# A change to a kernel

A Trainium2 kernel in Tile. Each change is traced through the code before it is run; then its result is given, and at the end why.

## The inputs

From the reference program:

~~~python
D_MODEL = 1024
BATCH = 1
SEQ = 1024
DEPTH = 1
CHUNK = 64
Q_BLOCK = 128
NORM_EPS = 1e-6
MLA_HEADS = 8
MLA_Q_RANK = 384
MLA_KV_RANK = 256
MLA_NOPE = 64
MLA_ROPE = 32
MLA_QK_DIM = MLA_NOPE + MLA_ROPE
MLA_V = 64
ROPE_THETA = 10000.0
FOX_HEADS = 8
FOX_HEAD_DIM = 64
FOX_WIDTH = FOX_HEADS * FOX_HEAD_DIM
SSM_HEADS = 16
SSM_HEAD_DIM = 64
SSM_INNER = SSM_HEADS * SSM_HEAD_DIM
SSM_GROUPS = 2
SSM_STATE = 128
SSM_CONV = 4
SSM_XBC = SSM_INNER + 2 * SSM_GROUPS * SSM_STATE
D_FF = 2816
FFN_CONV = 3
N_BRANCH = 3
MLA_OUT = MLA_HEADS * MLA_V
MLA_IN = MLA_Q_RANK + MLA_KV_RANK + MLA_ROPE
FOX_IN = 3 * FOX_WIDTH + FOX_HEADS
SSM_IN = SSM_INNER + SSM_XBC + SSM_HEADS
GATE_IN = N_BRANCH * D_MODEL
D_IN = MLA_IN + FOX_IN + SSM_IN + GATE_IN
kernel_name = "hybrid_mla_fox_ssd_gated_block"
~~~

The reference program's inputs, by name, type and shape:

~~~text
x: float32 [1, 1024, 1024]
positions: int32 [1, 1024]
norm_mix_g: float32 [1, 1024]
w_in: float32 [1, 1024, 7864]
b_gate: float32 [1, 3072]
mla_q_norm_g: float32 [1, 384]
mla_w_uq: float32 [1, 384, 768]
mla_kv_norm_g: float32 [1, 256]
mla_w_ukv: float32 [1, 256, 1024]
mla_q_gain: float32 [1, 96]
mla_k_gain: float32 [1, 96]
fox_q_gain: float32 [1, 64]
fox_k_gain: float32 [1, 64]
fox_b_f: float32 [1, 8]
ssm_conv_w: float32 [1, 4, 1536]
ssm_conv_b: float32 [1, 1536]
ssm_dt_bias: float32 [1, 16]
ssm_A_log: float32 [1, 16]
ssm_D: float32 [1, 16]
ssm_norm_g: float32 [1, 1024]
w_br_mla: float32 [1, 512, 1024]
w_br_fox: float32 [1, 512, 1024]
w_br_ssm: float32 [1, 1024, 1024]
w_out: float32 [1, 1024, 1024]
norm_ffn_g: float32 [1, 1024]
ffn_w_up: float32 [1, 1024, 5632]
ffn_conv_w: float32 [1, 3, 5632]
ffn_conv_b: float32 [1, 5632]
ffn_w_down: float32 [1, 2816, 1024]
~~~

## The kernel

This version passes the check below. Parts that the changes do not touch are left out, as marked.

~~~python
import math
from contextlib import ExitStack
import numpy as np
import concourse.bass as bass
import concourse.tile as tile
from concourse import mybir
from concourse.masks import make_identity
from concourse._compat import with_exitstack
F32 = mybir.dt.float32
F32R = mybir.dt.float32r
BF16 = mybir.dt.bfloat16
I32 = mybir.dt.int32
# ... lines 13 to 17 left out
P = 128
D = 1024
S = 1024
NT = S // P
# ... lines 22 to 29 left out
NFH = NFF // 2
# ... lines 31 to 33 left out
def block_kernel(ctx: ExitStack, tc: tile.TileContext, x, positions, norm_mix_g, w_in, b_gate,
# ... lines 35 to 39 left out
    V, A, G, T, SY = nc.vector, nc.scalar, nc.gpsimd, nc.tensor, nc.sync
    def TP(name, bufs, **kw):
        if kw.get("space") != DRAM:
            kw["reuse_waits"] = "tile"
        return tc.tile_pool(name=name, bufs=bufs, **kw)
# ... lines 45 to 71 left out
    wsum_d = scratch([NFH, P, 4, 512], "wsum_d")
# ... lines 73 to 79 left out
    G.affine_select(out=tri, in_=ones, compare_op=ALU.is_ge, fill=0.0, base=0,
                    pattern=[[1, P]], channel_multiplier=-1)
    strict = const([P, P], F32, "strict")
    G.affine_select(out=strict, in_=ones, compare_op=ALU.is_gt, fill=0.0, base=0,
                    pattern=[[-1, P]], channel_multiplier=1)
    mfox = const([P, P], BF16, "mfox")
    G.memset(mfox, 0.0)
    G.affine_select(out=mfox, in_=mfox, compare_op=ALU.is_ge, fill=NEG, base=0,
                    pattern=[[-1, P]], channel_multiplier=1)
# ... lines 89 to 101 left out
    def uid(s):
        cnt[0] += 1
        return f"{s}_{cnt[0]}"
# ... lines 105 to 127 left out
        for _ in range(3):
# ... lines 129 to 141 left out
        for _ in range(3):
# ... lines 143 to 161 left out
    def norm_root(spool, ss, on_pool=False, fix=lambda i: i):
        v = spool.tile([P, 1], F32, name=uid("nv"), tag="nv")
        fix(V.tensor_scalar(v, ss, 1.0 / D, EPS, op0=ALU.mult, op1=ALU.add))
# ... lines 165 to 193 left out
    pjp = ExitStack()
# ... lines 195 to 199 left out
    def rope_tables(rp):
        def rt():
            return rp.tile([P, NT, 16], F32, name=uid("rt"), tag="rt", bufs=8)
        def rts(a, m, b):
            o = rt()
            G.tensor_scalar(o, a, float(m), float(b), op0=ALU.mult, op1=ALU.add)
# ... lines 206 to 215 left out
        tc.keep_in_program_order(G.tensor_copy(pos_f, pos_i))
# ... lines 217 to 255 left out
        yield
        tc.keep_in_program_order(V.scalar_tensor_tensor(out=ra, in0=rc, scalar=-1.0, in1=rc, op0=ALU.mult, op1=ALU.max))
        tc.keep_in_program_order(A.activation(sin, rc, AF.Sin))
        tc.keep_in_program_order(A.activation(cos, ra, AF.Sin, bias=hpi, scale=-1.0))
    def columns(rp):
# ... lines 261 to 278 left out
        yield
# ... lines 280 to 285 left out
        for dst, srcs in ((pc_f1, (ffn_conv_w[:, 0, :], ffn_conv_w[:, 1, :])),
# ... lines 287 to 290 left out
            yield
# ... lines 292 to 296 left out
    pmla = ExitStack()
    chp = pmla.enter_context(TP("chp", 1, side="right"))
# ... lines 299 to 304 left out
    uqp = pmla.enter_context(TP("uqp", 1, side="right"))
    uqv = mla_w_uq[0].rearrange("(k p) c -> p k c", p=P)
    ukvv = mla_w_ukv[0].rearrange("(k p) c -> p k c", p=P)
    with ExitStack() as p0:
        mp = p0.enter_context(TP("mp0", 2))
        pa = ExitStack()
        ap_ = pa.enter_context(TP("ap", 2, side="right"))
        xts = []
        def load_x(t, fix=lambda i: i):
            xt = ap_.tile([P, D], F32, name=uid("xt"), tag="xt", bufs=3)
# ... lines 315 to 328 left out
        gmix = ap_.tile([P, D], F32, name="gmix", tag="gmix", bufs=1)
        row = ap_.tile([P, D], F32, name=uid("xn"), tag="xn")[0:1, :]
# ... lines 331 to 395 left out
        def compressed(t, p1, p2):
# ... lines 397 to 404 left out
            V.tensor_scalar(v[:, 0:1], ss[:, 0:1], 1.0 / 384, EPS, op0=ALU.mult, op1=ALU.add)
            V.tensor_scalar(v[:, 1:2], ss[:, 1:2], 1.0 / 256, EPS, op0=ALU.mult, op1=ALU.add)
# ... lines 407 to 427 left out
        def wsteps(pcs):
# ... lines 429 to 432 left out
            for hl, src in pcs:
# ... lines 434 to 436 left out
                if len(raws) > 6:
                    yield
                    one()
            while raws:
                yield
# ... lines 442 to 466 left out
        for t in range(NT):
# ... lines 468 to 470 left out
            if t == 1:
                next(tables)
            if t == 5:
                for _ in ustep:
                    pass
                step = wsteps([(parts(uk, k, c, 256), ukvv[:, k, c:c + 256])
                               for c in range(0, 1024, 256) for k in range(2)])
                next(step)
            if t == 6:
                next(tables, None)
                pa.close()
                ukp = pmla.enter_context(TP("ukp", 1, side="right"))
# ... lines 483 to 485 left out
                for _ in step:
                    pass
                vraws = []
                pvr = ExitStack()
                vrp = pvr.enter_context(TP("vrp", 1, side="right"))
# ... lines 491 to 497 left out
            if t >= 2:
                next(cols, None)
# ... lines 500 to 510 left out
            if 1 <= t <= 4:
                next(ustep, None)
                next(ustep, None)
    pw0 = ctx.enter_context(ExitStack())
# ... lines 515 to 520 left out
    pvr.close()
    with ExitStack() as pm:
# ... lines 523 to 528 left out
        def rope(eng, dst, src, c, s):
            a, b = src[:, :, 0:16], src[:, :, 16:32]
            t1, t2, t3, t4 = (mp.tile([P, 8, 16], F32, name=uid("rp"), tag=f"rp{i}", bufs=1) for i in range(4))
# ... lines 532 to 534 left out
            pin(eng.tensor_mul(t4, b, c))
            pin(eng.tensor_sub(dst[:, :, 0:16], t1, t2))
            pin(eng.tensor_add(dst[:, :, 16:32], t3, t4))
# ... lines 538 to 548 left out
        def kv_part(t, qn):
# ... lines 550 to 570 left out
            V.tensor_scalar(vq, ssq, 1.0 / 96, EPS, op0=ALU.mult, op1=ALU.add)
# ... lines 572 to 603 left out
        def pieces(h, l, srcs, shape):
            raws = []
            for i, (hs, ls, src) in enumerate(srcs):
# ... lines 607 to 609 left out
                if i > 0:
                    yield
                    split_here(*raws.pop(0))
            yield
# ... lines 614 to 624 left out
        def values():
            nonlocal step
            i = next(fxv)
            if i == NT:
                for _ in step:
                    pass
                vcols.append(v2)
            fox_values(i)
            next(step, None)
# ... lines 634 to 637 left out
        for t in range(NT):
# ... lines 639 to 647 left out
            next(step, None)
# ... lines 649 to 651 left out
            next(step, None)
# ... lines 653 to 661 left out
        for i in fxv:
            fox_values(i)
            next(step, None)
        for _ in step:
            pass
        units = 0
        def fx_bank():
            return acc("fx", "mv" if units % 3 == 2 else "mm")
# ... lines 670 to 675 left out
        for t in range(6):
# ... lines 677 to 680 left out
            units = t
            fx_head.append(fx_bank())
            fx_part(fx_head[t], t, 0, 4, lambda k: w0[0][:, k, :], lambda k: w0[1][:, k, :])
        units = 0
    pmla.close()
    pfl = ctx.enter_context(ExitStack())
    fpl = pfl.enter_context(TP("fill", 2, side="right"))
    w_first = [w0]
    for j in (2, 3):
        raw = fpl.tile([P, 2, 512], F32, name=uid("raw"), tag="wr")
        SY.dma_start(raw, w_inv[:, 2 * j:2 * j + 2, C_FQ:C_FQ + 512])
        w_first.append([fpl.tile([P, 2, 512], F32R, name=uid(n_), tag=n_) for n_ in ("wh", "wl")])
# ... lines 693 to 698 left out
    pf = ExitStack()
    fp = pf.enter_context(TP("fp", 1, side="right"))
# ... lines 701 to 705 left out
    yv, yn, e, rec, s_, s2, q_, mn = (ft(n) for n in ("yv", "yn", "e", "rec", "s_", "s2", "q_", "mn"))
# ... lines 707 to 711 left out
    V.tensor_mul(s_, e, rec)
    V.tensor_mul(s2, s_, s_)
    V.tensor_scalar_mul(q_, s2, 1.0 / 17)
    for c in (15, 13, 11, 9, 7, 5, 3):
        V.scalar_tensor_tensor(out=q_, in0=q_, scalar=1.0 / c, in1=s2, op0=ALU.add, op1=ALU.mult)
    V.scalar_tensor_tensor(out=q_, in0=q_, scalar=1.0, in1=s_, op0=ALU.add, op1=ALU.mult)
    V.tensor_scalar_max(mn[:, :, 8:24], yv[:, :, 8:24], 0.0)
    V.scalar_tensor_tensor(out=dt, in0=q_[:, :, 8:24], scalar=2.0, in1=mn[:, :, 8:24],
                           op0=ALU.mult, op1=ALU.add)
    lf = ft("lf", (P, NT, 8))
    V.tensor_scalar_min(mn[:, :, 0:8], yv[:, :, 0:8], 0.0)
    V.scalar_tensor_tensor(out=lf, in0=q_[:, :, 0:8], scalar=-2.0, in1=mn[:, :, 0:8],
                           op0=ALU.mult, op1=ALU.add)
    def gate_sums():
# ... lines 726 to 728 left out
        yield
# ... lines 730 to 738 left out
        yield
# ... lines 740 to 766 left out
        yield
# ... lines 768 to 777 left out
        yield
# ... lines 779 to 781 left out
        yield
        pt = tps([P, P])
        T.transpose(pt, cum, ident)
        ct = fp.tile([P, P], F32, name="ct", tag="ct")
        A.activation(ct, pt, AF.Copy)
        SY.dma_start(cum_d, ct)
    down_k, down_stores = iter(range(NFH)), []
# ... lines 789 to 808 stand in the diff
        kp = pin
        b = lambda hl, half, k: f32(hl[half][:, k:k + 2, :])
        stage = lambda: fpl.tile([P, 2, 512], F32, name=uid("Tf"), tag="t4", bufs=4)
        fine = lambda t, k, u: split_here(t[0][:, k:k + 2, :], t[1][:, k:k + 2, :], u)
        us = []
        for k in (0, 2):
            u = stage()
            us.append(u)
            kp(V.tensor_sub(u, b(hnl, 1, k + 4), b(hnl, 1, k)))
# ... lines 818 to 823 stand in the diff
            yield
        for i, k in enumerate((0, 2)):
            u = us[i]
            T4f.append(stage())
            kp(V.tensor_sub(T4f[-1], b(hnh, 0, k + 4), u))
            kp(V.tensor_add(T4f[-1], T4f[-1], b(hnl, 0, k + 4)))
# ... lines 830 to 832 left out
            yield
        for i in range(2):
            split_here(*T4p[i], T4f[i])
            yield
    gates = [(b, j) for b in (1, 0, 2) for j in range(NK)]
    GP = 1
    def gate_cols(b, j):
        return w_inv[:, :, C_G + b * D + j * P:C_G + b * D + j * P + P]
    def pair_gates(n):
        return gates[2 + 2 * (n - 6):4 + 2 * (n - 6)]
    def conv_raws(pool, tag):
        return [pool.tile([P, NK, P], F32, name=uid("wr"), tag=tag, bufs=2) for _ in range(2)]
    def conv_load(n, tiles):
# ... lines 846 to 849 left out
        for t, e in zip(tiles, srcs):
            SY.dma_start(t, e)
        return tiles
# ... lines 853 to 858 left out
    def conv_first():
        r = conv_load(0, conv_raws(fpl, "wr"))
        hl = lambda: [fpl.tile([P, NK, P], F32R, name=uid(n_), tag=n_) for n_ in ("wh", "wl")]
        yield
        S_ = [fpl.tile([P, NK, P], F32, name=uid("S"), tag="t4", bufs=4) for _ in range(2)]
        conv_sums(*r, *S_)
        yield
# ... lines 866 to 872 left out
        yield
# ... lines 874 to 876 left out
        def tile(self, shape, dt, name, tag):
            i = self.tags.setdefault(tag, len(self.tags))
            self.turn[tag] = j = 1 - self.turn.get(tag, 1)
            c0 = 16 * (2 * i + j)
            t = self.flat[:, c0:c0 + 16]
            return t if dt is F32 else t.bitcast(dt)
    with ExitStack() as px:
        xp = px.enter_context(TP("xp", 2))
        xs_ = Columns(small)
        def load_part(w, n, j, c0):
            if n == 0:
                raw = fpl.tile([P, 2, 512], F32, name=uid("raw"), tag="wr")
# ... lines 889 to 894 left out
            elif j < 2:
# ... lines 896 to 898 left out
            else:
                hl = [fpl.tile([P, 2, 512], F32R, name=uid(n_), tag=n_) for n_ in ("wh", "wl")]
# ... lines 901 to 914 left out
        def qk_pair(ps, ss):
            v = xs_.tile([P, 16], F32, name=uid("fv8"), tag="fv8")
            kp = pin
            kp(V.tensor_scalar(v, ss, 1.0 / 64, EPS, op0=ALU.mult, op1=ALU.add))
            r = xs_.tile([P, 16], F32, name=uid("fr8"), tag="fr8")
            rsqrt(xs_, r, v, 16, kp)
            for i, p in enumerate(ps):
# ... lines 922 to 924 left out
                yield qn
        def qk_out(qn, which, t):
# ... lines 927 to 930 left out
            sh = xp.tile([P, 4, P], F32R, name=uid("fsh"), tag="fsh")
            sl = xp.tile([P, 4, P], F32R, name=uid("fsl"), tag="fsl")
            A.activation(sh, pt, AF.Copy, scale=col)
            V.scalar_tensor_tensor(out=sl, in0=pt, scalar=col, in1=f32(sh), op0=ALU.mult, op1=ALU.subtract)
            for dst, st in zip(((fq_h, fq_l), (fk_h, fk_l))[which], (sh, sl)):
# ... lines 936 to 942 stand in the diff
        behind, parts_ = [], []
        rows4 = lambda hl, k0=0: tuple([e[:, k0 + k, :] for k in range(4)] for e in hl)
        halves = lambda hl: (lambda k: hl[0][:, k, :], lambda k: hl[1][:, k, :])
        pieces4 = lambda ps: (lambda k: ps[k // 2][0][:, k % 2, :], lambda k: ps[k // 2][1][:, k % 2, :])
        z11, z21 = (rows4((hnh[0], hnl[0]), k) for k in (0, 4))
# ... lines 948 to 968 left out
        def make_s2(p):
            r1 = z_raw(2 * p, 1, fpl, "wr", 2)
# ... lines 971 to 997 left out
        steps = []
        for name, make in (("S2", make_s2), ("S1", make_s1), ("S4", make_s4), ("S3", make_s3), ("22", make_22)):
            st_, fi_ = combo(name, make)
            for p in range(2):
                steps.append((st_, p))
                steps.append((fi_, p))
        todo = iter(steps)
        def prepare(n_):
            for _ in range(n_):
                e = next(todo, None)
                if e:
                    e[0](e[1])
        for n, (which, c0) in enumerate(chunks[:2]):
# ... lines 1011 to 1020 stand in the diff
                    parts_.pop(0)()
                p = fx_head[t] if units < 6 else fx_bank()
                fx_part(p, t, 4 if units < 6 else 0, NK, wh, wl)
                units += 1
                if len(behind) > 2:
                    qk_out(*behind.pop(0))
                if t % 2 == 0:
                    ss = xs_.tile([P, 16], F32, name=uid("fss"), tag="fss")
                    qk_sum(p, ss[:, 0:8])
                    p_even = p
# ... lines 1031 to 1037 stand in the diff
                        pass
                    pf.close()
                    t23 = pt23.enter_context(TP("t23", 1, side="right"))
# ... lines 1041 to 1047 stand in the diff
        T1_ = w0_tiles()
        T4p = [[fpl.tile([P, 2, 512], F32R, name=uid(n_), tag=n_) for n_ in ("wh", "wl")] for _ in range(2)]
        first_c = conv_first()
        zT1, zT2, zT3 = (rows4(e) for e in (T1_, T2_, T3_))
        zT4 = tuple([T4p[k // 2][i][:, k % 2, :] for k in range(4)] for i in range(2))
        X, Y, bank = [None] * 4, [None] * 4, [None] * 4
# ... lines 1054 to 1072 left out
        for q, (name, a, first, fn) in enumerate((
# ... lines 1074 to 1080 left out
            for t in range(4):
# ... lines 1082 to 1086 left out
                    g_ = wts(name)
                if first:
                    bank[t] = fx_bank()
                    units += 1
                z_product(bank[t], a, t, g_, first)
# ... lines 1092 to 1098 stand in the diff
                    next(first_c, None)
                next(token3, None)
                if q == 4 and t == 0:
                    bridge_raw = xp.tile([P, 2, 512], F32, name=uid("raw"), tag="raw", bufs=3).rearrange(
                        "p a (b c) -> p (a b) c", c=P)
# ... lines 1104 to 1109 left out
        for g in (token3, first_c):
            for _ in g:
                pass
        b_, j_ = gates[0]
        for half in range(2):
            p = fx_bank()
            units += 1
# ... lines 1117 to 1122 left out
            A.activation(g, p, AF.Tanh, bias=pc_g[:, 8 * b_ + j_:8 * b_ + j_ + 1], scale=0.5)
            SY.dma_start(g_d[b_][j_][:, 512 * half:512 * half + 512], g)
    pjp.close()
    def behind_(ins, other):
        tc.add_manual_dep(ins.ins, other.ins.name,
                          mybir.DependencyInfo(mybir.DependencyClass.NoSync, mybir.DependencyReason.DATA),
                          reason="behind")
        return ins
    def load_w(pool, src, nk=NK, behind=None):
# ... lines 1132 to 1135 left out
        i, _ = split(h, l, raw)
        if behind is not None:
            behind_(i, behind)
        return h, l
    with ExitStack() as pc_:
        cvp = pc_.enter_context(TP("cvp", 1))
        psp = pc_.enter_context(TP("psc", 1, space=PSUM))
        keepc = tc.keep_in_program_order
# ... lines 1144 to 1148 left out
        def c_hl():
            c_turn[0] += 1
            pool, bufs = (cvp, 1) if c_turn[0] % 3 == 0 else (fpl, 2)
# ... lines 1152 to 1169 left out
        def c_tmp(name, bufs=1):
            return cvp.tile([P, 512], F32, name=uid(name), tag=name, bufs=bufs)
        def conv(j, c):
            a = fpl.tile([P, S], F32, name=uid("ca"), tag="t4", bufs=4)
            A.activation(a, c, AF.Identity, bias=pc_g[:, 72 + j:73 + j], scale=pc_g[:, 60 + j:61 + j])
            for d in (1, 2, 3):
                w = pc_g[:, 24 + 12 * (3 - d) + j:25 + 12 * (3 - d) + j]
                V.scalar_tensor_tensor(out=a[:, d:], in0=c[:, :S - d], scalar=w, in1=a[:, d:],
                                       op0=ALU.mult, op1=ALU.add)
# ... lines 1179 to 1185 left out
        Xs = [c_tmp("X", 2) for _ in range(2)]
# ... lines 1187 to 1194 left out
        for n in range(last_n + 1):
            if n > 0:
                ri, rj = nxt
                if n < last_n:
                    nxt = conv_load(n + 1, conv_raws(*((cvp, "wr2") if n % 2 == 0 else (fpl, "wr"))))
                else:
                    raw_b = conv_raws(*((cvp, "wr2") if n % 2 == 0 else (fpl, "wr")))[0]
# ... lines 1202 to 1210 left out
            a0, b0, c0_, d0 = (c_bank() for _ in range(4))
# ... lines 1212 to 1232 left out
            cv = fpl.tile([P, S], F32, name=uid("cv"), tag="t4", bufs=4)
            if n < 6:
                A.activation(cg[:, 0:512], a0, AF.Copy)
            else:
                r0, r1 = (8 * b_ + j_ for b_, j_ in pair_gates(n))
# ... lines 1238 to 1245 left out
            else:
                A.activation(cg[:, 512:], cg[:, 512:], AF.Tanh, bias=pc_g[:, r0:r0 + 1], scale=0.5)
                A.activation(cv, cv, AF.Tanh, bias=pc_g[:, r1:r1 + 1], scale=0.5)
                for (b_, j_), t in zip(pair_gates(n), (cg, cv)):
                    SY.dma_start(g_d[b_][j_], t)
# ... lines 1251 to 1254 left out
        b_, j_ = gates[1]
        g = fpl.tile([P, S], F32, name=uid("gb"), tag="t4", bufs=4)
        for half in range(2):
# ... lines 1258 to 1264 left out
            A.activation(g[:, hs], p, AF.Tanh, bias=pc_g[:, 8 * b_ + j_:8 * b_ + j_ + 1], scale=0.5)
        SY.dma_start(g_d[b_][j_], g)
    pt23.close()
    order0.__exit__(None, None, None)
    psg = ctx.enter_context(ExitStack())
# ... lines 1270 to 1273 left out
    def later(us, fn, eng=None, cost=(0.0, 0.0), after=None):
        if sim[0] is not None:
            return sim[0].late(us, fn, eng, cost, after)
# ... lines 1277 to 1286 left out
    def force(h):
        if isinstance(h, Task):
            assert h.start is not None
        elif h is not None and any(e is h for e in queue):
            run_until(h[0])
    class Task:
        def __init__(self, eng, cost, fn, after=(), est=0.0, order=(9, 0), rings=(), name=None):
            self.eng, (self.pace, self.cost), self.fn = eng, cost, fn
            self.after, self.est, self.order, self.rings = [t for t in after if t is not None], est, order, rings
            self.name = name
            self.start = self.done = None
# ... lines 1298 to 1310 left out
    f_t4 = Ring(fpl, [P, S], F32, "t4", 4)
    f_wr, f_wh, f_wl = (Ring(fpl, [P, NK, P], d, n, 2) for n, d in (("wr", F32), ("wh", F32R), ("wl", F32R)))
    f_ps = [Ring(psf, [P, 512], F32, "mm", 1)]
    f_half = [0]
    def pin(ins):
        return ins if sim[0] is not None else tc.keep_in_program_order(ins)
    def fill_load(c0, now=False):
        raw, rl = f_wr.get()
        SY.dma_start(raw, w_inv[:, :, c0:c0 + P])
        h, _ = f_wh.get()
        l, _ = f_wl.get()
# ... lines 1322 to 1333 left out
    def all_fill():
        blocks = [(b, j, C_G + b * D + j * P) for b, j in gates[2 + 2 * GP:]]
        f_left[0] = 10.4 * len(blocks)
        nxt = fill_load(blocks[0][2], True)
        for n, (kind, j, c0) in enumerate(blocks):
# ... lines 1339 to 1341 left out
            yield [rl[0], f_t4.owner()]
            u, ul = f_t4.get()
            for half in range(2):
                f_half[0] += 1
                yield [f_ps[f_half[0] % len(f_ps)].owner()]
                ps, pl = f_ps[f_half[0] % len(f_ps)].get()
                hs = slice(512 * half, 512 * half + 512)
                for k in range(NK):
# ... lines 1350 to 1353 left out
                    if (k + 1) % grain[0] == 0 and k < NK - 1:
                        yield 0.65 * grain[0]
# ... lines 1356 to 1359 left out
                if half == 1:
                    ul[0] = later(wait + 2.0, lambda u=u, g=g_d[kind][j]: SY.dma_start(g, u), "D", (0.3, 5.0), [pl[0]])
                t_h = clk[0]
                yield 0.65 * grain[0]
                for _ in range(4):
                    if sim[0] is None and len(f_ps) == 1 and clk[0] - t_h < 1.5 + 0.65 * grain[0]:
                        yield 0.0
# ... lines 1367 to 1370 left out
    def advance(gen):
        c = next(gen, None)
        while isinstance(c, list):
            for h in c:
                force(h)
            c = next(gen, None)
# ... lines 1377 to 1386 left out
    def merge(streams, fill_us):
# ... lines 1388 to 1391 left out
        while st:
            s_ = min(st, key=prog)
            if s_[0] is fill and s_[2] >= s_[1] - 0.65:
                owed[0] -= s_[2]
                st.remove(s_)
                continue
            if held:
                v = [e for e in st if e[0] in tp_next]
                if v and prog(v[0]) <= prog(s_) + 0.15:
                    s_ = v[0]
                else:
                    flush()
            c = advance(s_[0])
            if c == 0.0:
                rest = [e for e in st if e is not s_ and not (e[0] is fill and e[2] >= e[1] - 0.65)]
                if rest:
                    s_ = min(rest, key=prog)
                    c = advance(s_[0])
            if c is None:
                st.remove(s_)
            else:
                s_[2] += c
    class Head:
        pass
# ... lines 1416 to 1444 left out
    class Sim:
# ... lines 1446 to 1455 left out
        def add(self, t):
            left = [d for d in t.after if d.start is None]
            t.left = len(left)
            for d in left:
                self.waits.setdefault(id(d), []).append(t)
            if t.eng != "P" and not left:
                self.ready[t.eng].append(t)
            return t
        def late(self, us, fn, eng, cost, after):
            self.count += 1
            est = self.now.start + us if after is None else 0.0
            return self.add(Task(eng, cost, fn, after or (), est, (5, self.count)))
        def est(self, t):
            if t.left:
                return None
            e = max([t.est] + [d.done + LATE for d in t.after])
            for r, _ in t.rings:
# ... lines 1473 to 1502 left out
        def fill_ready(self):
            while self.gen is not None:
                if any(h is not None and isinstance(h, Task) and h.start is None for h in self.blocked):
                    return None
                e = max([0.0] + [h.done + LATE for h in self.blocked if isinstance(h, Task)])
# ... lines 1508 to 1511 left out
        def fill_step(self, start):
            t = Task("P", (0.0, 0.0), lambda: None)
# ... lines 1514 to 1519 left out
            while True:
                c_ = next(self.gen, None)
# ... lines 1522 to 1524 left out
                if isinstance(c_, list):
                    self.blocked = [h for h in c_ if h is not None]
                    if any(isinstance(h, Task) and (h.start is None or h.done + LATE > start) for h in self.blocked):
                        if self.now.pace:
                            pass
# ... lines 1530 to 1535 left out
        def pick_pe(self):
# ... lines 1537 to 1546 left out
            if self.gen is not None and not any(isinstance(h, Task) and h.start is None for h in self.blocked):
                fe = max([f] + [h.done + LATE for h in self.blocked if isinstance(h, Task)])
            if t0 is not None:
                behind = self.used < self.total * min(1.0, self.worked / self.work) + self.lead
                if fe is None or (fe > t0 + 0.02 if behind else t0 < fe + SLACK):
# ... lines 1552 to 1556 left out
        def run(self, more):
            while True:
# ... lines 1559 to 1570 left out
                st, _, e, x = min(c, key=lambda k: k[:2])
# ... lines 1572 to 1574 left out
                elif x[1] is None:
# ... lines 1576 to 1583 left out
            return
    class Rel:
        def __init__(self, bufs):
            self.bufs, self.rel = bufs, []
    def cost_s(jp, n=3):
# ... lines 1589 to 1594 stand in the diff
        atp = pt__.enter_context(TP("atp", 2))
        psp = pt__.enter_context(TP("psa", 1, space=PSUM))
        PM, TH = 8, 4
        o_acc = psp.tile([P, 2, 256], F32, name="o", tag="o")
        r_s, r_tp, r_o, r_pm, r_th = Rel(2), Rel(2), Rel(2), Rel(PM), Rel(TH)
# ... lines 1600 to 1605 left out
        class Row:
            pass
        def row_tasks(sm, hd, i, last_t, seq):
            o, n = heads[hd], i + 1
            r = Row()
# ... lines 1611 to 1614 left out
            def chunk(ci):
# ... lines 1616 to 1628 left out
                return Task("P", (c, c + 0.17), fn, (), loaded_at[hd] if ci == 0 else 0.0, (3, seq),
# ... lines 1630 to 1639 left out
            m = Task("V", (d - 0.09, d), f_max, [ss[-1]], 0.0, (2, seq))
            d = 0.35 + 0.000835 * cols
            e = Task("A", (d - 0.115, d), f_exp, [m], 0.0, (2, seq), [(r_pm, last_t)])
            rc = Task("V", (0.07, 0.16), lambda: V.reciprocal(r.rs[:, 1:2], r.rs[:, 0:1]), [e], 0.0, (1, seq))
            d = 0.27 + 0.00084 * cols
            r.norm = Task("G", (d - 0.025, d), lambda: G.tensor_scalar(r.p[:, 0:cols], r.p[:, 0:cols], r.rs[:, 1:2], 0.0,
                                                                      op0=ALU.mult, op1=ALU.add), [rc], 0.0, (1, seq))
            ss[0].rings = [(r_s, e)]
            for t in (*ss, m, e, rc, r.norm):
                sm.add(t)
            sm.streams["S"] += ss
            r.first, r.last = ss[0], ss[-1]
            return r
        def unit_tasks(sm, hd, jp, seq):
            o = heads[hd]
            rows_, ts = [], []
            half = o_acc[:, jp % 2, :]
            n = jp + 1
            t_objs = [Task("P", (0, 0), None, (), 0.0, (2, seq)) for _ in range(n)]
            for i in (2 * jp, 2 * jp + 1):
                rows_.append(row_tasks(sm, hd, i, t_objs[-1], 2 * seq + i % 2))
# ... lines 1661 to 1667 left out
            st = Row()
            o1 = Task("A", (0.27, 0.38), f_o1, (), 0.0, (0, seq))
            o2 = Task("V", (0.33, 0.41), f_o2, [o1], 0.0, (0, seq))
            for kp in range(n):
# ... lines 1672 to 1675 left out
                x = Row()
# ... lines 1677 to 1698 left out
                t.fn, t.after = f_t, [r.norm for r in rows_]
# ... lines 1700 to 1702 left out
                h = Task("A", (d - 0.11, d), f_h, [t], 0.0, (1, seq))
                d = 0.12 + 0.00108 * off
                l = Task("V", (d - 0.09, d), f_l, [h], 0.0, (0, seq))
                c = 0.48 if full else 0.42
                v = Task("P", (c, c + 0.17), f_v, [l], 0.0, (0, seq), [(r_o, o2)] if kp == 0 else ())
                h.rings = [(r_th, v)]
                t.rings = [(r_tp, l)]
                for y in (t, h, l, v):
                    sm.add(y)
                sm.streams["T"].append(t)
                sm.streams["V"].append(v)
            o1.after = [v]
            for y in (o1, o2):
                sm.add(y)
            return rows_, v
        with tc.manual_schedule(engines={mybir.EngineType.PE, mybir.EngineType.Activation, mybir.EngineType.DVE,
                                         mybir.EngineType.Pool}):
            work = 227.0
            sm = Sim(fill, 86, work, 2.0)
            sim[0] = sm
            ends = {}
            def head(hd, at):
                heads[hd] = load_head(atp, *names[hd])
                load_values(atp, heads[hd])
                loaded_at[hd] = at
            def make(hd):
                for jp in range(4):
                    rows_, v = unit_tasks(sm, hd, jp, 4 * hd + jp)
                    ends[hd] = (rows_[-1].last, v)
                if hd + 2 < 16:
                    s_, v_ = ends[hd]
                    sm.add(Task("D", (0.3, 0.3), lambda hd=hd: head(hd + 2, sm.now.start + 8.0), [s_, v_], 0.0, (0, hd)))
            made = [0]
            def more(q=None):
# ... lines 1737 to 1742 stand in the diff
            more()
# ... lines 1744 to 1749 stand in the diff
    scaled = [None]
    ys_stores = []
    pfr = ExitStack()
    frp = pfr.enter_context(TP("frp", 1, side="right"))
    with ExitStack() as ps__:
# ... lines 1755 to 1765 left out
        def load_xs(o, c):
            o.xs = frp.tile([P, 2, 512], F32, name=uid("xs"), tag=f"ws{c % 2}").rearrange(
# ... lines 1768 to 1771 left out
        def ssd_a(o, c):
# ... lines 1773 to 1775 left out
            xT = pool.tile([P, D], F32, name=uid("xT"), tag="xT", bufs=1)
            for g in range(2):
# ... lines 1778 to 1781 left out
                yield 0.44
            yield 0.0
# ... lines 1784 to 1805 left out
            yield 0.65
            o.E = []
            for q in range(4):
# ... lines 1809 to 1817 left out
                yield 0.0
        def state3(ps, a, g, b, hs):
            for i, (a_, b_) in enumerate(((a[0], b[0]), (a[0], b[1]), (a[1], b[0]))):
                T.matmul(ps, a_[:, g, :], b_[:, hs, :], start=i == 0, stop=i == 2)
        def ssd_b(o, c, prev):
            zt, _ = f_t4.get()
            SY.dma_start(zt, z_d[c * P:c * P + P, :])
            st = lambda n: psp.tile([P, 512], F32, name=uid(n), tag="st", bufs=2)
            if c + 1 < NT:
# ... lines 1827 to 1837 left out
                yield 1.38
            for q in range(4):
                if q % 2 == 0:
                    py = psp.tile([P, 8, 64], F32, name=uid("py"), tag="py", bufs=2)
# ... lines 1842 to 1847 left out
                yield 0.9
                if q == 1 and prev is not None:
# ... lines 1850 to 1856 left out
                    yield 1.38
# ... lines 1858 to 1864 left out
            sq = pool.tile([P, D], F32, name=uid("ysq"), tag="ysq", bufs=1)
            A.activation(sq, yf, AF.Square, accum_out=ss)
            v = pool.tile([P, 1], F32, name=uid("yv1"), tag="yv1")
            G.tensor_scalar(v, ss, 1.0 / D, EPS, op0=ALU.mult, op1=ALU.add)
# ... lines 1869 to 1871 left out
        def ssd_c(o, c):
            yf = o.y.rearrange("p h d -> p (h d)")
            for g in range(2):
# ... lines 1875 to 1878 left out
                yield 0.44
                if g == 0 and c + 1 < NT:
                    yield 0.0
            ys_stores.append(SY.dma_start(ys_d[:, :, c * P:c * P + P].rearrange("j p s -> p j s"), o.yT))
        with tc.manual_schedule(engines={mybir.EngineType.PE}):
# ... lines 1884 to 1899 left out
            for _ in range(4):
                if advance(fill) is None:
                    break
    mix.close()
    with ExitStack() as pe_:
        wsp = pe_.enter_context(TP("wsp", 1, side="right"))
# ... lines 1906 to 1909 left out
        while advance(fill) is not None:
            pass
# ... lines 1912 to 1915 left out
        def ws_tiles():
            return [(frp, wsp)[i // 2].tile([P, 2, 512], F32, name=uid("ws"), tag=f"ws{i % 2}") for i in range(4)]
# ... lines 1918 to 1923 left out
        def out_half(b, j, half, g, ps):
            hs = slice(512 * half, 512 * half + 512)
            m = merged[j][:, hs]
            V.scalar_tensor_tensor(out=m if b == 1 else g[:, hs], in0=g[:, hs], scalar=1.0, in1=ps,
                                   op0=ALU.add, op1=ALU.mult)
# ... lines 1929 to 1937 left out
        for b, wsrc, nk in ((1, w_br_fox, 4), (0, w_br_mla, 4), (2, w_br_ssm, 8)):
# ... lines 1939 to 1941 left out
            for k in range(nk):
# ... lines 1943 to 1946 left out
                if b == 1 and k < 2:
                    raw = frp.tile([P, 2, 512], F32, name=uid("ar"), tag=f"ws{k}").rearrange("p a s -> p (a s)")
                else:
                    raw = fpl.tile([P, S], F32, name=uid("ar"), tag="t4", bufs=4)
# ... lines 1951 to 1959 left out
                        behind_(e[0], scaled[0])
                        if k == 1:
                            gate_behind[0] = e[0]
                            run_until(clk[0] + 100.0)
                ah.append(h)
# ... lines 1965 to 1971 stand in the diff
                if (b, j) == (0, 4):
                    early_raw = [t.rearrange("p a s -> p (a s)") for t in ws_tiles()]
                    for k in range(4):
                        SY.dma_start(early_raw[k], ys_d[k])
                if b == 0 and j >= 4:
                    early.append(ssm_operand(j - 4, early_raw[j - 4]))
                wh, wl = load_w(fpl, wv[:, :, j * P:j * P + P], nk, (scaled, gate_behind)[j][0] if b == 1 and j < 2 else None)
                g = fpl.tile([P, S], F32, name=uid("gl"), tag="t4", bufs=4)
# ... lines 1980 to 1984 left out
                for half, k0, k1 in parts:
                    hs = slice(512 * half, 512 * half + 512)
                    for k in range(k0, k1):
                        for i, (w_, a_) in enumerate(((wh, ah), (wh, al), (wl, ah))):
                            T.matmul(pss[half], w_[:, k, :], a_[k][:, hs], start=k == 0 and i == 0,
# ... lines 1990 to 1993 left out
    pfr.close()
    psg.close()
    fp3 = ctx.enter_context(TP("fill3", 1, side="right"))
    turn = [0]
    def whl():
        turn[0] += 1
        pool, bufs = (fp3, 1) if turn[0] % 3 == 0 else (fpl, 2)
        return [pool.tile([P, NK, P], F32R, name=uid(n), tag=n, bufs=bufs) for n in ("wh", "wl")]
    pt3 = ExitStack()
    t3p = pt3.enter_context(TP("t3p", 1, side="right"))
# ... lines 2004 to 2006 left out
    def norm2(t, xt):
        xn = fpl.tile([P, D], F32, name=uid("xn"), tag="t4", bufs=4)
# ... lines 2009 to 2011 left out
        V.tensor_scalar(v, ss, 1.0 / D, EPS, op0=ALU.mult, op1=ALU.add)
# ... lines 2013 to 2041 left out
    def raws(i, home=None):
        out_ = []
        for h, j in enumerate((i, i + NFF)):
            raw = home[h] if home else fpl.tile([P, NK, P], F32, name=uid("wr"), tag="wr", bufs=2)
# ... lines 2046 to 2051 left out
    def halves(raw, n=NK, behind=None):
# ... lines 2053 to 2056 left out
        i, _ = split(h, l, raw)
        if behind is not None:
            behind_(i, behind)
# ... lines 2060 to 2073 left out
    po_ = ExitStack()
    ops = [po_.enter_context(TP(f"op{i}", 1)) for i in range(5)]
    wov = w_out[0].rearrange("(k p) c -> p k c", p=P)
    oh, ol = [], []
    for nh in range(2):
        hl = []
        for kk in range(2):
            h, l = (ops[4 if nh else 2 * kk + i].tile([P, 4, 512], F32R, name=uid(n), tag=f"{n}{nh}{kk}")
                    for i, n in enumerate(("woh", "wol")))
            hl.append((h, l))
            for k in range(0, 4, 2):
                late = nh == 0 and kk == 1
                raw = fpl.tile([P, 2, 512], F32, name=uid("raw"), tag="t4" if late else "wr", bufs=4 if late else 2)
                SY.dma_start(raw, wov[:, 4 * kk + k:4 * kk + k + 2, 512 * nh:512 * nh + 512])
                if nh == 0:
                    for i in range(2):
                        e = split(h[:, k + i, :], l[:, k + i, :], raw[:, i, :])
                    if kk == 0 and k == 2:
                        pass
# ... lines 2093 to 2097 left out
    gff = bcast(norm_ffn_g[0], D, "gff", xrp)
    x2r = [None] * NT
    first = []
    units = [(t, nh) for nh in range(2) for t in range(3)] + [(t, nh) for t in range(3, NT) for nh in range(2)]
    head = [psp.tile([P, 512], F32, name=uid("wo"), tag="up", bufs=6) for _ in range(3)]
# ... lines 2103 to 2109 left out
    for t, nh in units:
        ns = slice(512 * nh, 512 * nh + 512)
        if nh == 0 and 4 <= t < 4 + FIRST:
# ... lines 2113 to 2121 left out
            else:
                raw = fpl.tile([P, NK, P], F32, name=uid("wr"), tag="t4", bufs=4)
                SY.dma_start(raw, upv[:, :, pairs[n] * P:pairs[n] * P + P])
                first.append(halves(raw) if n < 3 else raw)
        if nh == 0:
            x2r[t] = xrp.tile([P, D], F32, name=uid("x2"), tag="x2", bufs=3)
# ... lines 2128 to 2140 left out
    a_ = []
    for n in range(3):
        a_.append(bank("ua"))
        product(a_[n], first[n], 0, *B11)
    norm2(NT - 1, x2r[NT - 1])
    po_.close()
    pcb = ExitStack()
# ... lines 2148 to 2158 left out
    def first_copy(n):
        c_ = upb.tile([P, S], F32, name=uid("cg"), tag="cg", bufs=FIRST)
        pin(A.activation(c_[:, 512:], a_[n], AF.Copy))
        done_.append(c_)
    def second_copy(n):
        pin(A.activation(done_[n][:, 0:512], a_[n], AF.Copy))
    for n in range(3):
        first_copy(n)
    for n in range(3):
        product(a_[n], first[n], 4, *B21, first=False)
        second_copy(n)
    first[3] = halves(first[3])
    a_.append(bank("ua"))
    product(a_[3], first[3], 0, *B11)
# ... lines 2173 to 2179 left out
    product(a_[3], first[3], 4, *B21, first=False)
# ... lines 2181 to 2190 left out
    def tmp(name, bufs=1):
# ... lines 2192 to 2201 left out
    for n, i in enumerate(pairs):
# ... lines 2203 to 2206 left out
        else:
            hA = halves(ri, behind=e5_last if n == FIRST + 1 else None)
# ... lines 2209 to 2215 left out
        else:
            S12, S34 = sums(ri, rj, V if n == 1 else G)
            hS12 = halves(S12, behind=e7_ if n == 2 else None)
# ... lines 2219 to 2249 left out
        cv = fpl.tile([P, S], F32, name=uid("cv"), tag="t4", bufs=4)
# ... lines 2251 to 2257 left out
        def fir(j, c, other=None):
            a = fpl.tile([P, S], F32, name=uid("fa"), tag="t4", bufs=4)
# ... lines 2260 to 2262 left out
            for d in (1, 2):
                w = pc_f1[:, 44 * (2 - d) + j:44 * (2 - d) + j + 1]
                V.scalar_tensor_tensor(out=a[:, d:], in0=c[:, :S - d], scalar=w, in1=a[:, d:],
                                       op0=ALU.mult, op1=ALU.add)
# ... lines 2267 to 2279 left out
    wd = ffn_w_down[0].rearrange("(r p) c -> r p c", p=P)
    steps = ("P1", "P2", "P5", "P6", "P3", "P7", "P4")
    wsrc = {"P1": lambda k: wd[k, :, 0:512], "P2": lambda k: wd[k + NFH, :, 0:512],
            "P5": lambda k: wsum_d[k, :, 0, :], "P6": lambda k: wsum_d[k, :, 1, :],
            "P3": lambda k: wd[k + NFH, :, 512:], "P7": lambda k: wsum_d[k, :, 2, :],
            "P4": lambda k: wsum_d[k, :, 3, :]}
# ... lines 2286 to 2291 left out
    def load_step(n):
        name, k = steps[n // NFH], n % NFH
        early = n < EARLY
        if early:
            h, l = (e.rearrange("p k s -> p (k s)") for e in whl())
            raw = fpl.tile([P, S], F32, name=uid("dr"), tag="wr" if n < 2 else "t4", bufs=2 if n < 2 else 4)
# ... lines 2298 to 2314 left out
        elif name == "P6":
            G.tensor_sub(src[:, 0:512], src[:, 0:512], x0)
        elif name == "P3":
            G.tensor_sub(x0, x0, kept[k][:, 0:512])
        elif name == "P7":
# ... lines 2320 to 2323 left out
    pcb.close()
    pt3.close()
    phn.close()
# ... lines 2327 to 2346 left out
    for pi, name in enumerate(steps):
# ... lines 2348 to 2353 left out
        for k in range(NFH):
# ... lines 2355 to 2362 left out
            if pi == len(steps) - 1 and NFH - LAST <= k:
# ... lines 2364 to 2374 left out
        for m in range(4):
            if name == "P1":
                A.activation(X_[m], ps[m], AF.Copy)
            elif name == "P6":
                V.tensor_add(X_[m], ps[m], X_[m])
            elif name == "P5":
                A.activation(Y_[m], ps[m], AF.Copy)
            elif name == "P2":
                V.tensor_add(res[m], ps[m], res[m])
                store(res[m], m, *rc)
            elif name == "P3":
# ... lines 2386 to 2388 left out
            elif name == "P7":
# ... lines 2390 to 2397 left out
_INS = ['x', 'positions', 'norm_mix_g', 'w_in', 'b_gate', 'mla_q_norm_g', 'mla_w_uq', 'mla_kv_norm_g',
        'mla_w_ukv', 'mla_q_gain', 'mla_k_gain', 'fox_q_gain', 'fox_k_gain', 'fox_b_f', 'ssm_conv_w',
        'ssm_conv_b', 'ssm_dt_bias', 'ssm_A_log', 'ssm_D', 'ssm_norm_g', 'w_br_mla', 'w_br_fox',
        'w_br_ssm', 'w_out', 'norm_ffn_g', 'ffn_w_up', 'ffn_conv_w', 'ffn_conv_b', 'ffn_w_down']
# ... lines 2402 to 2420 left out
~~~

## The check

Each version is built for the chip and then run in the instruction-level simulator with its race detector on. The run must end, and the outputs must be finite and agree with the reference within bounds. A version can fail by a data race, a semaphore race, a deadlock, NaN or inf, wrong values, a read of memory that it has not written, or a refusal by the build. The simulator fills memory that was never written with NaN and refuses most reads of bytes that still belong to an earlier tile. Tile gives a tile its slot at its first write; tiles of one tag take their slots in the order in which the code first writes them, while other ready work may be reordered; a deadlock over slots is found when the kernel is built. The race detector takes semaphore waits and drains, with what follows from them, as order. Queue order serves between TensorE's matmuls and transposes, except in the row-tile case below; on another engine it does not order a compute instruction's write after an earlier compute instruction's read, whatever the distance. It also counts as data races, when nothing orders them, two engines on one PSUM bank and 32-partition quadrant, reads included; two matmuls from different row tiles of one tiling mode into one bank and quadrant; and two Pool instructions in which different Q7 cores both read or both write the same 16 partitions, the cores being counted from each operand's start partition. A wait on an engine's compute instruction covers its earlier compute instructions. Most reads of SBUF or PSUM bytes last written under another tensor's name are refused, padding included.

## Change 1, to the kernel above

~~~diff
--- before.py
+++ after.py
@@ -789,20 +789,31 @@
     def down_flush():
         while down_stores:
             down_stores.pop(0)()
-    def down_sums(tiles):
+    def down_sums(tiles, steps=False):
         down_flush()
         k = next(down_k)
         w1, w2, s12, s34 = tiles
         for w, r in ((w1, k), (w2, k + NFH)):
-            tc.keep_in_program_order(SY.dma_start(
-                w, ffn_w_down[0, r * P:r * P + P, :].rearrange("p (b c) -> p b c", b=2)))
-        G.tensor_sub(s12[:, 0, :], w1[:, 1, :], w1[:, 0, :])
-        G.tensor_sub(s34[:, 0, :], w2[:, 1, :], w1[:, 1, :])
-        G.tensor_sub(s12[:, 1, :], w2[:, 1, :], s12[:, 0, :])
-        G.tensor_sub(s34[:, 1, :], w2[:, 0, :], s12[:, 1, :])
-        for c, s_ in ((0, s12), (2, s34)):
-            down_stores.append(lambda c=c, s_=s_: tc.keep_in_program_order(
-                SY.dma_start(wsum_d[k, :, c:c + 2, :], s_)))
+            i = SY.dma_start(w, ffn_w_down[0, r * P:r * P + P, :].rearrange("p (b c) -> p b c", b=2))
+            if not steps:
+                tc.keep_in_program_order(i)
+        def ops():
+            if steps:
+                yield
+            for d_, a_, b_ in ((s12[:, 0, :], w1[:, 1, :], w1[:, 0, :]), (s34[:, 0, :], w2[:, 1, :], w1[:, 1, :]),
+                               (s12[:, 1, :], w2[:, 1, :], s12[:, 0, :]), (s34[:, 1, :], w2[:, 0, :], s12[:, 1, :])):
+                G.tensor_sub(d_, a_, b_)
+                if steps:
+                    yield
+            for c, s_ in ((0, s12), (2, s34)):
+                down_stores.append(lambda c=c, s_=s_: tc.keep_in_program_order(
+                    SY.dma_start(wsum_d[k, :, c:c + 2, :], s_)))
+            if steps:
+                yield
+        if steps:
+            return ops()
+        for _ in ops():
+            pass
     pt23 = ExitStack()
     T4f = []
     def token_sums():
@@ -818,6 +829,7 @@
             kp(V.tensor_add(u, u, b(hnh, 1, k + 4)))
             kp(V.tensor_sub(u, u, b(hnh, 1, k)))
             fine(T3_, k, u)
+            yield
             kp(V.tensor_add(u, u, b(hnh, 0, k)))
             kp(V.tensor_add(u, u, b(hnl, 0, k)))
             fine(T2_, k, u)
@@ -936,7 +948,6 @@
                 dv_ = dst.rearrange("(a b) d s -> b d a s", b=2)
                 for b in range(2):
                     SY.dma_start(dv_[b, 0:64, :, t * P:(t + 1) * P], f32(st[64 * b:64 * b + 64, :, :]))
-        DOWN_FOX = (1, 4, 7)
         chunks = [(0, C_FQ), (1, C_FQ + 512), (3, C_Z)]
         w = w_first
         sums = gate_sums()
@@ -1011,10 +1022,6 @@
             wh, wl = getter(w, n, 0), getter(w, n, 1)
             w = []
             for t in range(NT):
-                if units in DOWN_FOX:
-                    down_sums([fpl.tile([P, 2, 512], F32, name=uid("ws"), tag="t4", bufs=4) for _ in range(4)])
-                elif units == DOWN_FOX[-1] + 3:
-                    down_flush()
                 if t % 2 == 0:
                     parts_.append(load_part(w, n + 1, t // 2, chunks[n + 1][1]))
                 if len(parts_) > 1 or t > 4 and parts_:
@@ -1031,7 +1038,7 @@
                 else:
                     qk_sum(p, ss[:, 8:16])
                     behind += [(qn, which, t - 1 + i) for i, qn in enumerate(qk_pair((p_even, p), ss))]
-                if units >= 6 and n * NT + t < 11:
+                if units >= 8 and n * NT + t < 11:
                     next(sums, None)
                 if n * NT + t == 11:
                     for _ in sums:
@@ -1041,7 +1048,7 @@
                     T3_, T2_ = ([t23.tile([P, 4, 512], F32R, name=n_ + e, tag=n_ + e) for e in "hl"]
                                 for n_ in ("T3", "T2"))
                     token3 = token_sums()
-                if n * NT + t > 11 and n * NT + t <= 11 + 2:
+                if n * NT + t > 11 and n * NT + t <= 11 + 4:
                     next(token3, None)
                 if n * NT + t > 12:
                     prepare(1)
@@ -1092,7 +1099,7 @@
                 fn(t)
                 if parts_:
                     parts_.pop(0)()
-                if behind:
+                if behind and (q or t or len(behind) > 3):
                     qk_out(*behind.pop(0))
                 prepare(1)
                 if q == 5 and t in (0, 2):
@@ -1589,6 +1596,8 @@
         return sum(n * max(b - a, 256) / 2400 for i in (2 * jp, 2 * jp + 1) for a, b in row_chunks(i)) + 0.1
     def cost_v(jp):
         return 0.88 * jp + 0.33 + 0.39
+    pds = ExitStack()
+    dsp = pds.enter_context(TP("dsp", 1, side="right"))
     ORDER = "VTS"
     SLACK = 0.15
     with ExitStack() as pt__:
@@ -1737,6 +1746,22 @@
                 if made[0] < 16 and made[0] in heads:
                     make(made[0])
                     made[0] += 1
+            def down_chain(at, after):
+                x = Row()
+                def f_load():
+                    x.t = [dsp.tile([P, 2, 512], F32, name=uid("ws"), tag=f"ws{i}") for i in range(4)]
+                    x.ops = down_sums(x.t, True)
+                    next(x.ops)
+                ts = [Task("D", (0.6, 6.0), f_load, after, at, (9, 0))]
+                for _ in range(4):
+                    ts.append(Task("G", (1.35, 1.45), lambda: next(x.ops), [ts[-1]], 0.0, (9, 0)))
+                ts.append(Task("D", (0.6, 4.0), down_flush, [ts[-1]], 0.0, (9, 0)))
+                for t in ts:
+                    sm.add(t)
+                return ts[-1]
+            d_ = None
+            for i in range(6):
+                d_ = down_chain(8.0 + 45.0 * i, [d_] if d_ else [])
             head(0, 1.0)
             head(1, 6.0)
             more()
@@ -1744,6 +1769,7 @@
             sm.run(more)
             clk[0] = max(sm.free.values())
             sim[0] = None
+        pds.close()
     FILL_SSD = [(f_left[0] - 6.0 - 23.0) / 8] * 8 + [12.0, 24.5]
     pw0.close()
     f_ps.append(Ring(psg.enter_context(TP("psfill2", 1, space=PSUM)), [P, 512], F32, "mm", 1))
@@ -1965,7 +1991,7 @@
                 al.append(l)
             wv = wsrc[0].rearrange("(k p) c -> p k c", p=P)
             for j in range(NK):
-                if (b, j) in ((1, 1), (1, 3), (1, 5), (1, 7), (0, 1), (2, 1), (2, 3), (2, 5)):
+                if (b, j) in ((1, 4), (0, 0), (2, 1), (2, 3), (2, 5)):
                     down_sums(ws_tiles())
                 elif (b, j) in ((0, 3), (2, 6)):
                     down_flush()
~~~

### Trace

1. The diff, hunk by hunk:
   - `down_sums` gains `steps`. It now holds a generator `ops()` with yields between its four Pool subtractions and before its stores are queued. In steps mode its two loads are no longer kept in program order.
   - `token_sums` gains one `yield` between the T3 and T2 parts.
   - `DOWN_FOX` and its three `down_sums` calls (tag `t4`, 4 buffers) leave the fox loop, with a `down_flush` at `units == 10`.
   - `gate_sums` starts at `units >= 8`, not 6. `token3` is advanced at indices 12 to 15, not 12 and 13.
   - `qk_out` is held back at `q == 0, t == 0` unless `len(behind) > 3`.
   - A new pool `dsp` (right side, tags `ws0`..`ws3`, one buffer each) opens before the attention pools and closes after them.
   - `down_chain` builds Sim tasks, and six chains are added.
   - The late `down_sums` calls drop from eight to five.

2. Count of `down_k`. `D_FF = 2816` gives 22 row blocks of 128, so `NFH = NFF // 2` is 11, agreeing with `wsum_d` rows 0..10. Before: 3 + 8 = 11 calls. After: 6 chains + 5 late calls, (1,4), (0,0), (2,1), (2,3), (2,5), = 11. `next(down_k)` runs at the call, outside `ops()`, so it never runs out. Chains take k = 0..5 if they are created in order, which `[d_]` forces; late calls take 6..10.

3. Non-steps mode. `ops()` contains `yield`, so it is always a generator. With `steps=False`, `for _ in ops(): pass` runs the body in one go: four subtractions, then two appends to `down_stores`. The late calls thus behave as before. The next call's leading `down_flush()`, or the flush at (0,3) and (2,6), issues the stores. For k = 10, taken at (2,5), the flush at (2,6) comes after. That path is sound.

4. Steps mode, by hand. Does each chain reach its appends? `f_load` runs `x.ops = down_sums(x.t, True)` and then `next(x.ops)`.
   - next 1 (`f_load`): stops at the first `if steps: yield`, before any subtraction.
   - next 2 (first G task): `s12[:, 0, :]` written, stops at the yield in the loop.
   - next 3: `s34[:, 0, :]`, yield.
   - next 4: `s12[:, 1, :]`, yield.
   - next 5 (fourth G task): `s34[:, 1, :]` written, stops at the yield inside the loop's fourth trip.

   The loop `for _ in range(4)` in `down_chain` makes exactly four G tasks. The code that appends to `down_stores` lies after the fourth loop yield and would need a sixth `next`. Nothing printed gives it.

5. Could another line resume the generator? `x` is local to `down_chain` and `x.ops` is named only in `f_load` and the four lambdas. The last task is `Task("D", (0.6, 4.0), down_flush, ...)`, which only pops what is in `down_stores`. Dropping a suspended generator does not run its remaining statements. `Sim.run` is partly left out, but a task holds a single `fn` with one `start` and one `done`, and running it twice would also break the matmul and load tasks. So `down_flush` at the end of each chain finds an empty list.

6. The consequence is that for k = 0..5 no `SY.dma_start(wsum_d[k, :, c:c + 2, :], s_)` is ever issued. Six of the eleven row blocks of `wsum_d` have no writer. Is there another writer? `wsum_d = scratch([NFH, P, 4, 512], "wsum_d")` allocates it, and the only printed store is the one in `down_sums`.

7. Who reads them? `wsrc` gives `"P5": lambda k: wsum_d[k, :, 0, :]`, `"P6"` column 1, `"P7"` column 2 and `"P4"` column 3. `load_step(n)` takes `k = n % NFH`, and the step loop runs `for k in range(NFH)`, so k = 0..5 are loaded in all four steps. P5 comes third in `steps`, so k = 0 of P5 is the first such read. That DRAM was never written, hence is filled with NaN, which then enters split, matmul and `Y_[m]`, if the read itself is not what is reported. Some `load_step` lines are left out, but the printed lambdas name `wsum_d` as the source.

8. Remaining places. Slots of `dsp`: chain 2's load needs the release of `ws0` and `ws1` by chain 1's subtractions, which are earlier Pool instructions. `d_` orders the creation, and Tile makes the waits. Four tiles of 2 × 512 × 4 B make 16 KiB per partition; the region's total cannot be formed from the printed lines.

9. Pool operands are all SBUF fp32 tiles over 128 partitions, so there is no PSUM access, which the Trainium skill forbids for this engine. In `s12[:, 1, :] = w2 - s12[:, 0, :]`, each Q7 core reads only its own 16 partitions, those of `s12[:, 0, :]` written by itself.

10. `token_sums`: the first loop now has two yields per k. Calls at 12, 13, 14 and 15 run k=0 T3, k=0 T2, k=2 T3 and k=2 T2, so T2 and T3 are complete by the end of the fox loop, as two calls made them before. The second part, `T4f`, still begins with the later `next(token3, None)`.

11. `gate_sums`: drained at index 11 by `for _ in sums`, before `pf.close()`, whatever the start. `behind`: at `q = 0, t = 0` one pop may be skipped; later trips pop one each. The deciding depth of `qn` buffers is in left-out lines.

12. Weighing. The missing `next` holds on every schedule: six blocks of `wsum_d` are stored by nobody and read by P5, P6, P7 and P4. No build rule seen stops it earlier. The forecast is a failure by a read of never-written memory. The nearest rival name for the same event is the NaN that this memory supplies.

Verdict before the run: it reads memory that it has not written, or goes out of bounds (chance of passing: 4 in 100).

### Result

The version produced NaN or inf.

~~~text
NonfiniteError: wsum_d_91 has 65536 nan elements, 100%
~~~

## Trying a fix

Steps 4 to 6 found this fault. The 65536 NaN elements at 100% in `wsum_d_91` match one 128 by 512 slice of an unstored block. The fourth Pool task has to reach the appends, so each yield belongs before its subtraction.

~~~diff
--- before.py
+++ after.py
@@ -799,11 +799,9 @@
                 tc.keep_in_program_order(i)
         def ops():
-            if steps:
-                yield
             for d_, a_, b_ in ((s12[:, 0, :], w1[:, 1, :], w1[:, 0, :]), (s34[:, 0, :], w2[:, 1, :], w1[:, 1, :]),
                                (s12[:, 1, :], w2[:, 1, :], s12[:, 0, :]), (s34[:, 1, :], w2[:, 0, :], s12[:, 1, :])):
-                G.tensor_sub(d_, a_, b_)
                 if steps:
                     yield
+                G.tensor_sub(d_, a_, b_)
             for c, s_ in ((0, s12), (2, s34)):
                 down_stores.append(lambda c=c, s_=s_: tc.keep_in_program_order(
~~~

The first `next` still stops before any subtraction; the next four issue one each, and the last also queues both stores before the closing yield, so no StopIteration arises and `down_flush` finds two entries. The late calls run unchanged. New are twelve stores in kept order, each holding its `dsp` slot until done; a conflict with another kept transfer on that queue would show as a deadlock, which seems unlikely because the same store form served before. Chance of passing: 88 in 100.

The patched version passed the check.

The run confirms that the stores now reach `wsum_d` and that the twelve kept stores cause no deadlock; the patched version was not run on a chip. The patch cures the fault and gives up no part of the change: each task still issues one subtraction. The last "G" task now also queues the stores. Another place to mend is the chain's last task, which could resume `x.ops` before `down_flush`.

## Why change 1 failed

A generator runs no further than its last `next`; the rule is Python's, not the chip's. Before the change, `down_sums` was straight-line code, so every call reached its `down_stores.append` lines by itself. A chip would lack the stores too and would multiply whatever those DRAM bytes held (not run).

The trace in hindsight. The cause was reached. Step 4 decided it, and steps 6 and 7 carried it to the unwritten blocks and their readers.

The call counts of step 2 and the 16 KiB of step 8 hold. Step 1 is false on one point: `pds.close()` is indented inside `with ExitStack() as pt__:`, so `dsp` closes before the attention pools, not after them. The failure does not turn on it, since the patched version closes `dsp` at the same place.

Step 12 put the read of never-written memory ahead of the NaN it supplies; the message reports that NaN, so the verdict named the wrong class for the right event.

Step 5 rested on the partly omitted `Sim.run`. The failure, and the pass once the fifth `next` reaches the appends, bear out its reading that no other line resumed the generator to its stores. Step 7 rested on omitted lines of `load_step`; the message names `wsum_d` but not the load that read it. The depth of the `qn` buffers in step 11 lay in left-out lines; the patched version holds the same code there.

To carry over. When straight-line code becomes a generator stepped by scheduled tasks, count the `next` calls against the yields, and check that the statements after the last counted yield, here the queueing of stores, are reached before the task that consumes them.
